# A change to a kernel

A Trainium2 kernel in Tile for eight cores. Each change is traced through the code before it is run; then its result is given, and at the end why.

## The inputs

From the reference program:

~~~python
D_MODEL = 1024
BATCH = 1
SEQ = 512
DEPTH = 1
N_MIXERS = 3
HEAD_DIM = 64
N_HEADS = D_MODEL // HEAD_DIM
Q_DIM = N_HEADS * HEAD_DIM
Q_BLOCK = 128
ALIBI_MAX = 8.0
NORM_EPS = 1e-6
NEG_BIG = -1e30
FORCE_SCORE = 1e4
NSA_KV_HEADS = 4
NSA_GROUP = N_HEADS // NSA_KV_HEADS
NSA_KV_DIM = NSA_KV_HEADS * HEAD_DIM
CMP_BLOCK = 32
CMP_STRIDE = 16
CMP_HIDDEN = 256
SEL_BLOCK = 64
N_SELECT = 16
NSA_WINDOW = 512
NSA_IN = Q_DIM + 6 * NSA_KV_DIM + 3 * N_HEADS
SWA_KV_HEADS = 2
SWA_GROUP = N_HEADS // SWA_KV_HEADS
SWA_KV_DIM = SWA_KV_HEADS * HEAD_DIM
SWA_WINDOW = 128
SWA_IN = Q_DIM + 2 * SWA_KV_DIM
FOX_HEADS = N_HEADS
FOX_IN = 3 * Q_DIM + FOX_HEADS
D_FF = 2816
CONV_WIDTH = 3
N_NSA_LAYERS = (DEPTH - 0 + N_MIXERS - 1) // N_MIXERS
N_SWA_LAYERS = (DEPTH - 1 + N_MIXERS - 1) // N_MIXERS
N_FOX_LAYERS = (DEPTH - 2 + N_MIXERS - 1) // N_MIXERS
kernel_name = 'hybrid_nsa_swa_fox_convglu'
_drawn_inputs = setup_float32
def setup_float32(seed: int = 0) -> dict:
    key = jax.random.key(0)
    k = jax.random.split(key, 20)
    def dense(kk, shape, fan_in):
        return jax.random.normal(kk, shape, jnp.float32) * fan_in ** -0.5
    def gain(kk, shape):
        return 1.0 + 0.05 * jax.random.normal(kk, shape, jnp.float32)
    return {
        'x': jax.random.normal(k[0], (BATCH, SEQ, D_MODEL), jnp.float32),
        'attn_norm': gain(k[1], (DEPTH, D_MODEL)),
        'mlp_norm': gain(k[2], (DEPTH, D_MODEL)),
        'final_norm': gain(k[3], (D_MODEL,)),
        'nsa_w_in': dense(k[4], (N_NSA_LAYERS, D_MODEL, NSA_IN), D_MODEL),
        'nsa_cmp_pos': 0.1 * jax.random.normal(k[5], (N_NSA_LAYERS, 2, CMP_BLOCK, HEAD_DIM), jnp.float32),
        'nsa_cmp_w1': dense(k[6], (N_NSA_LAYERS, 2, CMP_BLOCK * HEAD_DIM, CMP_HIDDEN), CMP_BLOCK * HEAD_DIM),
        'nsa_cmp_w2': dense(k[7], (N_NSA_LAYERS, 2, CMP_HIDDEN, HEAD_DIM), CMP_HIDDEN),
        'nsa_w_out': dense(k[8], (N_NSA_LAYERS, Q_DIM, D_MODEL), Q_DIM),
        'swa_w_in': dense(k[9], (N_SWA_LAYERS, D_MODEL, SWA_IN), D_MODEL),
        'swa_sinks': 0.5 * jax.random.normal(k[10], (N_SWA_LAYERS, N_HEADS), jnp.float32),
        'swa_w_out': dense(k[11], (N_SWA_LAYERS, Q_DIM, D_MODEL), Q_DIM),
        'fox_w_in': dense(k[12], (N_FOX_LAYERS, D_MODEL, FOX_IN), D_MODEL),
        'fox_f_bias': jax.random.uniform(k[13], (N_FOX_LAYERS, FOX_HEADS), jnp.float32, minval=2.0, maxval=5.0),
        'fox_w_out': dense(k[14], (N_FOX_LAYERS, Q_DIM, D_MODEL), Q_DIM),
        'mlp_w_up': dense(k[15], (DEPTH, D_MODEL, 2 * D_FF), D_MODEL),
        'mlp_conv_w': dense(k[16], (DEPTH, CONV_WIDTH, 2 * D_FF), CONV_WIDTH),
        'mlp_conv_b': 0.02 * jax.random.normal(k[17], (DEPTH, 2 * D_FF), jnp.float32),
        'mlp_w_down': dense(k[18], (DEPTH, D_FF, D_MODEL), D_FF),
    }
def setup_float32(seed=0):
    import zlib
    import numpy as np
    out = dict(_drawn_inputs(seed))
    spreads = {}
    factors = {'mlp_conv_b': 4.121}
    for name, (base, spread) in spreads.items():
        noise = np.random.default_rng([zlib.crc32(name.encode()), seed]).standard_normal(out[name].shape)
        drawn = base * np.exp(spread * noise) if base else spread * noise
        out[name] = __import__('jax').numpy.asarray(drawn.astype(out[name].dtype))
    for name, factor in factors.items():
        out[name] = (out[name] * factor).astype(out[name].dtype)
    return out
def setup_inputs():
    return {k: jnp.asarray(v).astype(jnp.bfloat16) for k, v in setup_float32(0).items()}
~~~

## The kernel

This version passes the check below.

~~~python
import numpy as np
import ml_dtypes
import concourse.bass as bass
from concourse import mybir
from concourse.libnrt import TRN2_NUM_CORES_PER_NODE, PhysicalAddress, get_dma_mask_from_physical
from concourse.libnrt import physical_to_logical_core_id
BF = mybir.dt.bfloat16
F32 = mybir.dt.float32
AF = mybir.ActivationFunctionType
ALU = mybir.AluOpType
AX = mybir.AxisListType
GROUPS = [list(range(8))]
T = 512
D = 1024
KT = 8
BIG = 1.0e30
EPS = 1e-6
FF = 2816
FC = 352
CH = (128, 128, 96)
def input_shard_spec():
    return {
        "nsa_cmp_pos": (None, "hbm", None, None),
        "nsa_cmp_w1": (None, "hbm", None, None),
        "nsa_cmp_w2": (None, "hbm", None, None),
    }
def kernel(tc, ins, outs):
    nc = tc.nc
    out = outs[0]
    bf = ml_dtypes.bfloat16
    slopes = (2.0 ** (-8.0 * np.arange(1, 17) / 16)).astype(np.float32)
    c_slope = nc.inline_tensor(np.broadcast_to(slopes, (128, 16)).copy(), name="c_slope")
    wv = ins["nsa_w_in"][0].rearrange("(k p) c -> p k c", p=128)
    xin = ins["x"][0]
    with tc.sbuf_pool(name="sb", bufs=1) as sb, tc.psum_pool(name="ps", bufs=1) as pp, \
            tc.sbuf_pool(name="wk", bufs=4) as wkp:
        NB = {"st": 5, "o": 2, "a": 1}
        E = mybir.EngineType
        def bank(shape, name, tag, dt=F32):
            return pp.tile(shape, dt, name=name, tag=tag, bufs=NB[tag])
        cg = sb.tile([128, 8, 96], BF, name="cg")
        oA = sb.tile([128, 8, 64], BF, name="oA")
        hg0 = sb.tile([128, 8, 4, 64], BF, name="hg0")
        hg1 = [sb.tile([128, 8, 2, 64], BF, name=f"hg1_{c}") for c in range(2)]
        ags = [sb.tile([128, 8, 64], BF, name=f"ag{j}") for j in range(3)]
        rbg = sb.tile([128, 8, 64], F32, name="rbg")
        fg = [sb.tile([128, 7, 256], BF, name=f"fg{p}") for p in range(2)]
        xt = sb.tile([128, 4, D], BF, name="xt")
        xv = xin.rearrange("(i p) d -> p i d", p=128)
        par = sb.tile([16, 128], BF, name="par")
        nc.sync.dma_start(out=par[0:8, :], in_=ins["attn_norm"][0].rearrange("(k p) -> k p", p=128))
        for i in range(4):
            eng = nc.scalar if i % 2 == 0 else nc.sync
            eng.dma_start(out=xt[:, i, :], in_=xv[:, i, :])
        pid = nc.sync.partition_id()
        grp = pid // 2
        kv = pid % 2
        pool_pid = nc.gpsimd.partition_id()
        pgrp = pool_pid // 2
        wu_kv = sb.tile([128, KT, 2, 64], BF, name="wu_kv")
        wq = sb.tile([128, KT, 128], BF, name="wq")
        wkk = sb.tile([128, KT, 2, 64], BF, name="wkk")
        wvg = sb.tile([128, KT, 134], BF, name="wvg")
        nc.sync.dma_start(out=wu_kv[:, :, 0, :], in_=wv[:, :, bass.ds(grp * 64 + kv * 256 + 1024, 64)])
        nc.sync.dma_start(out=wq[:], in_=wv[:, :, bass.ds(pid * 128, 128)])
        nc.sync.dma_start(out=wkk[:, :, 0, :], in_=wv[:, :, bass.ds(grp * 64 + 1536, 64)])
        nc.sync.dma_start(out=wkk[:, :, 1, :], in_=wv[:, :, bass.ds(grp * 64 + 2048, 64)])
        nc.sync.dma_start(out=wvg[:, :, 0:64], in_=wv[:, :, bass.ds(grp * 64 + 1792, 64)])
        nc.sync.dma_start(out=wvg[:, :, 64:128], in_=wv[:, :, bass.ds(grp * 64 + 2304, 64)])
        nc.sync.dma_start(out=wvg[:, :, 128:134], in_=wv[:, :, bass.ds(pid * 6 + 2560, 6)])
        w1 = sb.tile([128, 16, 256], BF, name="w1")
        w1v = ins["nsa_cmp_w1"][0, 0].rearrange("(a i d) h -> a d i h", a=2, d=64)
        for a in range(2):
            nc.sync.dma_start(out=w1[a * 64:(a + 1) * 64, :, :], in_=w1v[a])
        xo = sb.tile([64, D], BF, name="xo")
        nc.sync.dma_start(out=xo[:], in_=xin[bass.ds(pid * 64, 64), :])
        cpar = sb.tile([8, FC], BF, name="cpar")
        for s in range(2):
            off = pid * FC + s * FF
            nc.sync.dma_start(out=cpar[4 * s:4 * s + 3, :], in_=ins["mlp_conv_w"][0][:, bass.ds(off, FC)])
            nc.sync.dma_start(out=cpar[4 * s + 3:4 * s + 4, :], in_=ins["mlp_conv_b"][0:1, bass.ds(off, FC)])
        gf = sb.tile([128, 512], BF, name="gf")
        for s in range(2):
            nc.sync.dma_start(out=gf[s * 64:(s + 1) * 64, :],
                              in_=ins["final_norm"][s * 512:(s + 1) * 512].partition_broadcast(64))
        wo = sb.tile([128, KT, D], BF, name="wo")
        wov = ins["nsa_w_out"][0].rearrange("(k p) c -> p k c", p=128)
        def load_wo(q):
            nc.sync.dma_start(out=wo[:, 2 * q:2 * q + 2, :], in_=wov[:, 2 * q:2 * q + 2, :])
        load_wo(0)
        load_wo(1)
        load_wo(2)
        wup = sb.tile([128, KT, 2, FC], BF, name="wup")
        wupv = ins["mlp_w_up"][0].rearrange("(k p) c -> p k c", p=128)
        wd = sb.tile([128, 3, KT, D], BF, name="wd")
        wdv = ins["mlp_w_down"][0].rearrange("(r c) d -> c r d", r=8)
        def load_wup(q, s):
            nc.sync.dma_start(out=wup[:, 4 * q:4 * q + 4, s, :],
                              in_=wupv[:, 4 * q:4 * q + 4, bass.ds(pid * FC + s * FF, FC)])
        load_wup(0, 0)
        def load_wd(j, q0, q1):
            n = CH[j]
            nc.sync.dma_start(out=wd[0:n, j, q0:q1, :], in_=wdv[j * 128:j * 128 + n, q0:q1, :])
        def gate(dst, src):
            nc.gpsimd.tensor_copy(dst, src)
        with tc.manual_schedule(engines={E.PE, E.Activation, E.DVE, E.Pool}):
            eps = sb.tile([128, 1], F32, name="eps")
            ones = sb.tile([128, 512], BF, name="ones")
            nc.vector.memset(ones[:], 1.0)
            ident = sb.tile([128, 128], BF, name="ident")
            cs16 = sb.tile([128, 16], F32, name="cs16")
            nc.gpsimd.dma_start(out=cs16[:], in_=c_slope[:, :])
            nc.gpsimd.affine_select(ident[:], ones[:, 0:128], pattern=[[-1, 128]], compare_op=ALU.is_equal, fill=0.0,
                                    base=0, channel_multiplier=1)
            nc.vector.memset(eps[:], EPS)
            nident = sb.tile([128, 128], BF, name="nident")
            warm = sb.tile([128, 4], F32, name="warm")
            nc.scalar.activation(warm[:, 0:1], eps[:], AF.Sqrt)
            scr = bank([128, 512], "scr", "o")
            for _ in range(6):
                nc.tensor.matmul(scr[:], ones[:, 0:128], ones[:], start=True, stop=True)
            V = sb.tile([128, 4, 2, 65], BF, name="V")
            nc.vector.memset(V[:], 1.0)
            qz = sb.tile([128, 2, T], BF, name="qz")
            nc.vector.memset(qz[64:128, 0, :], 0.0)
            nc.vector.memset(qz[0:64, 1, :], 0.0)
            prm = sb.tile([128, 16], F32, name="prm")
            p_ps = bank([128, 16], "p_ps", "a", BF)
            nc.tensor.transpose(p_ps[:, 0:8], par[0:8, :], ident[0:8, 0:8])
            dist = sb.tile([128, 512], F32, name="dist")
            nc.gpsimd.iota(dist[:], pattern=[[-1, 512]], base=384, channel_multiplier=0,
                           allow_small_or_imprecise_dtypes=True)
            kpos = sb.tile([128, 4], F32, name="kpos")
            nc.gpsimd.iota(kpos[:], pattern=[[-128, 4]], base=0, channel_multiplier=1,
                           allow_small_or_imprecise_dtypes=True)
            slope = sb.tile([128, 2], F32, name="slope")
            nb = sb.tile([128, 2, 512], F32, name="nb")
            kb4 = sb.tile([128, 2, 4], F32, name="kb4")
            distc = sb.tile([128, 4, 32], F32, name="distc")
            nc.gpsimd.iota(distc[:], pattern=[[128, 4], [-16, 32]], base=-31, channel_multiplier=1,
                           allow_small_or_imprecise_dtypes=True)
            nc.gpsimd.dma_start(out=par[8:16, :], in_=ins["mlp_norm"][0].rearrange("(k p) -> k p", p=128))
            pos_t = sb.tile([16, 2, 64], BF, name="pos_t")
            nc.gpsimd.dma_start(out=pos_t[:], in_=ins["nsa_cmp_pos"][0, 0].rearrange("(a i) d -> i a d", a=2))
            w2 = sb.tile([128, 2, 2, 64], BF, name="w2")
            w2v = ins["nsa_cmp_w2"][0, 0].rearrange("(c p) d -> p c d", p=128)
            nc.gpsimd.dma_start(out=w2[:, :, 0, :], in_=w2v)
            nmask = sb.tile([128, 128], BF, name="nmask")
            nc.gpsimd.memset(nmask[:], 0.0)
            nc.gpsimd.affine_select(nmask[:], nmask[:], pattern=[[-1, 128]], compare_op=ALU.is_ge, fill=-BIG,
                                    base=0, channel_multiplier=1)
            maskT = sb.tile([128, 4, 128], BF, name="maskT")
            nc.gpsimd.memset(maskT[:], 0.0)
            nc.gpsimd.affine_select(maskT[:], maskT[:], pattern=[[0, 4], [1, 128]], compare_op=ALU.is_ge, fill=BIG,
                                    base=0, channel_multiplier=-1)
            permt = sb.tile([128, 128], BF, name="permt")
            nc.gpsimd.tensor_copy(permt[:, 0:64], ident[:, 64:128])
            nc.gpsimd.tensor_copy(permt[:, 64:128], ident[:, 0:64])
            blk = sb.tile([128, 16, 32], BF, name="blk")
            nc.gpsimd.memset(blk[:], 0.0)
            nbc = sb.tile([128, 4, 2, 32], F32, name="nbc")
            cu = sb.tile([128, 96], BF, name="cu")
            vc = sb.tile([64, 2, 64], BF, name="vc")
            pairf = sb.tile([128, 128], F32, name="pairf")
            cd = [[sb.tile([128, T], BF, name=f"cd{q}_{n}") for n in range(2)] for q in range(2)]
            for q in range(2):
                for n in range(2):
                    nc.gpsimd.memset(cd[q][n][:, 0:2], 0.0)
        with tc.collective(replica_groups=GROUPS,
                           shared_outs=[cg[:], oA[:], hg0[:], hg1[0][:], hg1[1][:], rbg[:]] + [a[:] for a in ags] + [f[:] for f in fg],
                           sems=13) as cc:
            order = tc.manual_schedule(engines={E.PE, E.Activation, E.DVE, E.Pool})
            order.__enter__()
            sem_cg, sem_oa, sem_h0, sem_h1, sem_h2, sem_a0, sem_a1, sem_a2, sem_rb, *sem_f = cc.sems
            nc.gpsimd.tensor_copy(slope[:], cs16[:, bass.ds(pool_pid * 2, 2)])
            nc.gpsimd.tensor_copy(wu_kv[:, :, 1, :], wu_kv[:, :, 0, :])
            nc.gpsimd.memset(cu[:], 0.0)
            nc.gpsimd.memset(vc[:], 0.0)
            nc.gpsimd.tensor_copy(w2[:, :, 1, :], w2[:, :, 0, :])
            ss = sb.tile([128, 4], F32, name="ss")
            rs = sb.tile([128, 4], F32, name="rs")
            rs2 = sb.tile([128, 2, 4], BF, name="rs2")
            hT = sb.tile([128, KT, T], BF, name="hT")
            hps = [bank([128, 4, 256], f"hps{n}", "st", BF) for n in range(4)]
            def square(i):
                if i == 1:
                    junk = wkp.tile([128, D], BF, name="junkv", tag="jj", bufs=3)
                    nc.vector.tensor_tensor_reduce(junk[:], xt[:, i, :], xt[:, i, :], scale=1.0, scalar=0.0,
                                                   op0=ALU.mult, op1=ALU.add, accum_out=ss[:, i:i + 1])
                else:
                    junk = wkp.tile([128, D], BF, name="junk", tag="jj", bufs=3)
                    nc.scalar.activation(junk[:], xt[:, i, :], AF.Square, accum_out=ss[:, i:i + 1])
            def evac(k, half, eng):
                dst = hT[:, k, half * 256:half * 256 + 256]
                src = hps[2 * half + k // 4][:, k % 4, :]
                if eng == 0:
                    nc.vector.tensor_scalar(dst, src, prm[:, k:k + 1], None, op0=ALU.mult)
                else:
                    nc.scalar.activation(dst, src, AF.Copy, scale=prm[:, k:k + 1])
            def root(half):
                sl = slice(2 * half, 2 * half + 2)
                nc.scalar.activation(rs[:, sl], ss[:, sl], AF.Sqrt, bias=eps[:], scale=1.0 / D)
            def rstd(half):
                sl = slice(2 * half, 2 * half + 2)
                nc.vector.reciprocal(rs[:, sl], rs[:, sl])
                nc.vector.tensor_copy(rs2[:, 0, sl], rs[:, sl])
                nc.vector.tensor_tensor(rs2[:, 1, sl], rs[:, sl], rs2[:, 0, sl], op=ALU.subtract)
            rb = sb.tile([128, T], F32, name="rb")
            def rb_mm(half):
                ps = bank([128, 256], "rb_ps", "o")
                for i in range(2):
                    for v in range(2):
                        nc.tensor.matmul(ps[:, i * 128:(i + 1) * 128],
                                         rs2[:, v, 2 * half + i:2 * half + i + 1].to_broadcast([128, 128]),
                                         ident[:], start=(v == 0), stop=(v == 1))
                return ps
            for half in range(2):
                for i in (2 * half, 2 * half + 1):
                    for k in range(KT):
                        nc.tensor.transpose(hps[2 * half + k // 4][:, k % 4, (i % 2) * 128:(i % 2) * 128 + 128],
                                            xt[:, i, k * 128:(k + 1) * 128], ident[:])
            square(0)
            square(1)
            nc.vector.tensor_copy(prm[:, 0:8], p_ps[:, 0:8])
            square(2)
            root(0)
            for k in range(4):
                evac(k, 0, 0)
            for k in (6, 7):
                evac(k, 0, 1)
            square(3)
            root(1)
            for k in (4, 5):
                evac(k, 0, 0)
            rstd(0)
            for k in range(4):
                evac(k, 1, 0)
            rstd(1)
            nc.vector.tensor_scalar(nident[:], ident[:], -1.0, None, op0=ALU.mult)
            def proj(ps, w, half, k0=0, k1=KT):
                for k in range(k0, k1):
                    nc.tensor.matmul(ps, w(k), hT[:, k, half * 256:half * 256 + 256], start=(k == 0), stop=(k == KT - 1))
            wu_of = lambda k: wu_kv[:, k].rearrange("p a d -> p (a d)")
            wq_of = lambda k: wq[:, k]
            wk_of = lambda k: wkk[:, k].rearrange("p a d -> p (a d)")
            k1 = sb.tile([128, T], BF, name="k1")
            k2 = sb.tile([128, T], BF, name="k2")
            def q_out(ps, half):
                sl = slice(half * 256, half * 256 + 256)
                for h in range(2):
                    p0, p1 = h * 64, h * 64 + 64
                    nc.vector.scalar_tensor_tensor(qz[p0:p1, h, sl], ps[p0:p1, :], -0.125, rb[p0:p1, sl],
                                                   op0=ALU.mult, op1=ALU.mult)
            def k_out(ps, half):
                sl = slice(half * 256, half * 256 + 256)
                nc.vector.tensor_tensor(k1[:, sl], ps[:], rb[:, sl], op=ALU.mult)
            def k_swap(half):
                sl = slice(half * 256, half * 256 + 256)
                ps = bank([128, 256], "k2_ps", "o")
                nc.tensor.matmul(ps[:], permt[:], k1[:, sl], start=True, stop=True)
                nc.scalar.activation(k2[:, sl], ps[:], AF.Copy)
            u_ps = bank([128, T], "u_ps", "a")
            proj(u_ps[:, 0:256], wu_of, 0)
            rb0_ps = rb_mm(0)
            nc.scalar.activation(rb[:, 0:256], rb0_ps[:], AF.Copy)
            for k in range(4, KT):
                evac(k, 1, 1)
            qa_ps = bank([128, 256], "qa_ps", "st")
            proj(qa_ps[:], wq_of, 0)
            q_out(qa_ps, 0)
            for h in range(2):
                nc.vector.tensor_scalar(nb[:, h, 256:512], dist[:, 256:512], slope[:, h:h + 1], None, op0=ALU.mult)
                nc.gpsimd.affine_select(nb[:, h, 384:512], nb[:, h, 384:512], pattern=[[-1, 128]],
                                        compare_op=ALU.is_ge, fill=BIG, base=0, channel_multiplier=1)
            proj(u_ps[:, 256:512], wu_of, 1, 0, 4)
            ka_ps = bank([128, 256], "ka_ps", "st")
            proj(ka_ps[:], wk_of, 0)
            k_out(ka_ps, 0)
            pos_ps = bank([128, 16], "pos_ps", "o", BF)
            nc.tensor.transpose(pos_ps[:], pos_t[:].rearrange("i a d -> i (a d)"), ident[0:16, 0:16])
            posT = sb.tile([128, 16], F32, name="posT")
            rb1_ps = rb_mm(1)
            nc.scalar.activation(rb[:, 256:512], rb1_ps[:], AF.Copy)
            proj(u_ps[:, 256:512], wu_of, 1, 4, 8)
            gt = sb.tile([128, 4, 2, 3], F32, name="gt")
            nmt = sb.tile([128, 4, 4], BF, name="nmt")
            PTs = {}
            UN = ((0, 0), (1, 1), (0, 1), (1, 0))
            def mx(i, u):
                W = 128 * (i + 1)
                h, b = UN[u]
                kk = k1 if h == b else k2
                s_ps = bank([128, T], "s_ps", "st")
                nc.tensor.matmul(s_ps[:, 0:W], qz[:, h, i * 128:(i + 1) * 128], kk[:, 0:W], start=True, stop=True)
                jk = wkp.tile([128, T], BF, name="jk", bufs=2)
                nc.vector.tensor_tensor_reduce(jk[:, 0:W], s_ps[:, 0:W], nb[:, h, 512 - W:512], scale=1.0,
                                               scalar=BIG, op0=ALU.add, op1=ALU.min,
                                               accum_out=nmt[:, i, 2 * h + b:2 * h + b + 1])
            nmk = {i: sb.tile([128, 4, 128], BF, name=f"nmk{i}") for i in (2, 3)}
            def masked(i, eng):
                eng.tensor_tensor(nmk[i][:], nmask[:].unsqueeze(1).to_broadcast([128, 4, 128]),
                                  nmt[:, i].unsqueeze(2).to_broadcast([128, 4, 128]), op=ALU.add)
            def prob(i, dd):
                t_ps = bank([128, 4, 128], "t_ps", "st")
                kb = i - dd
                by_pe = dd == 0 and i < 2
                if by_pe:
                    nc.tensor.matmul(t_ps[:], ident[:], maskT[:], start=True, stop=False, skip_group_check=True)
                for n, (h, b) in enumerate(UN):
                    kk = k1 if h == b else k2
                    nc.tensor.matmul(t_ps[:, 2 * h + b, :], kk[:, kb * 128:(kb + 1) * 128],
                                     qz[:, h, i * 128:(i + 1) * 128], start=(n == 0 and not by_pe), stop=False,
                                     skip_group_check=True)
                for u in range(4):
                    nc.tensor.matmul(t_ps[:, u, :],
                                     nmk[i][:, u] if dd == 0 and not by_pe else nmt[:, i, u:u + 1].to_broadcast([128, 128]), nident[:],
                                     start=False, stop=True, skip_group_check=True)
                for h in range(2):
                    PT = wkp.tile([128, 2, 128], BF, name="PT", bufs=20)
                    nc.scalar.activation(PT[:], t_ps[:, 2 * h:2 * h + 2], AF.Exp, bias=kb4[:, h, dd:dd + 1], scale=-1.0)
                    PTs[i, h, dd] = PT
            def some(o_ps, i, dd, first, last):
                for h in range(2):
                    for b in range(2):
                        nc.tensor.matmul(o_ps[:, 2 * h + b, :], PTs[i, h, dd][:, b, :], V[:, i - dd, b, :],
                                         start=(first and h == 0 and b == 0), stop=last, skip_group_check=True)
            def values(i, tag="o"):
                o_ps = bank([128, 4, 65], "o_ps", tag)
                for dd in range(i + 1):
                    some(o_ps, i, dd, dd == 0, dd == i)
                return o_ps
            def scaled(o_ps, i):
                rc = wkp.tile([128, 2, 2], F32, name="rc")
                on = wkp.tile([128, 2, 2, 64], BF, name="on")
                nc.vector.reciprocal(rc[:].rearrange("p h b -> p (h b)"), o_ps[:, :, 64])
                yield on
                nc.vector.tensor_tensor(rc[:], rc[:], gt[:, i, :, 1:3], op=ALU.mult)
                yield on
                nc.vector.tensor_tensor(on[:].rearrange("p b h d -> p h b d"),
                                        o_ps[:, :, 0:64].rearrange("p (h b) d -> p h b d", h=2),
                                        rc[:].unsqueeze(3).to_broadcast([128, 2, 2, 64]), op=ALU.mult)
                yield on
            def back(on, i):
                ps, o = OT[i]
                for b in range(2):
                    nc.tensor.matmul(ps[:, o:o + 128], on[:, b].rearrange("p h d -> p (h d)"), ident[:],
                                     start=False, stop=(b == 1), skip_group_check=True)
            def vproj(i):
                v_ps = bank([128, 134], "v_ps", "o")
                for k in range(KT):
                    nc.tensor.matmul(v_ps[:], hT[:, k, i * 128:(i + 1) * 128], wvg[:, k, :],
                                     start=(k == 0), stop=(k == KT - 1))
                src = v_ps[:, 0:128].rearrange("p (b d) -> p b d", b=2)
                g = gt[:, i].rearrange("p h b -> p (h b)")
                if i < 2:
                    nc.scalar.activation(V[:, i, :, 0:64], src, AF.Copy, scale=rs[:, i:i + 1])
                    nc.scalar.activation(g, v_ps[:, 128:134], AF.Copy, scale=rsh[:, i:i + 1])
                else:
                    nc.vector.tensor_scalar(V[:, i, :, 0:64], src, rs[:, i:i + 1], None, op0=ALU.mult)
                    nc.vector.tensor_scalar(g, v_ps[:, 128:134], rsh[:, i:i + 1], None, op0=ALU.mult)
            def dummies(n, rhs, w=512):
                w_ps = bank([128, 512], "w_ps", "st")
                for _ in range(n):
                    nc.tensor.matmul(w_ps[:, 0:w], ones[:, 0:128], rhs, start=True, stop=True)
            rsh = sb.tile([128, 4], F32, name="rsh")
            mx(1, 0)
            mx(1, 1)
            k_swap(0)
            nc.scalar.activation(warm[:, 1:2], rs[:, 3:4], AF.Exp, scale=0.0)
            mx(0, 0)
            mx(0, 1)
            for h in range(2):
                nc.scalar.activation(nb[:, h, 0:256], dist[:, 0:256], AF.Copy, scale=slope[:, h:h + 1])
                nc.scalar.activation(kb4[:, h, :], kpos[:], AF.Copy, scale=slope[:, h:h + 1])
            nc.vector.tensor_copy(posT[:], pos_ps[:])
            us = sb.tile([128, T], BF, name="us")
            nc.vector.tensor_tensor(us[:], u_ps[:], rb[:], op=ALU.mult)
            qb_ps = bank([128, 256], "qb_ps", "st")
            proj(qb_ps[:], wq_of, 1, 0, 4)
            nc.gpsimd.tensor_scalar(rsh[:], rs[:], 0.5, None, op0=ALU.mult)
            vproj(0)
            mx(1, 2)
            mx(1, 3)
            proj(qb_ps[:], wq_of, 1, 4, 8)
            for a in (1, 0):
                p0, p1 = a * 64, a * 64 + 64
                (nc.vector, nc.gpsimd)[a].tensor_tensor(
                    blk[p0:p1, :, 0:31],
                    us[p0:p1, 16 * a:16 * a + 496].rearrange("p (n i) -> p i n", i=16),
                    posT[p0:p1, :].unsqueeze(2).to_broadcast([64, 16, 31]), op=ALU.add)
            q_out(qb_ps, 1)
            kb_ps = bank([128, 256], "kb_ps", "o")
            proj(kb_ps[:], wk_of, 1)
            k_out(kb_ps, 1)
            mx(0, 2)
            mx(0, 3)
            for h in range(2):
                nc.scalar.activation(nbc[:, :, h, :], distc[:], AF.Copy, scale=slope[:, h:h + 1])
                nc.gpsimd.affine_select(nbc[:, :, h, :], nbc[:, :, h, :], pattern=[[128, 4], [-16, 32]],
                                        compare_op=ALU.is_ge, fill=BIG, base=-31, channel_multiplier=1)
            c_ps = bank([128, 2, 32], "c_ps", "a")
            for hc in range(2):
                for i in range(16):
                    nc.tensor.matmul(c_ps[:, hc, :], w1[:, i, hc * 128:(hc + 1) * 128], blk[:, i, :],
                                     start=(i == 0), stop=(i == 15))
            cx = sb.tile([128, 2, 32], F32, name="cx")
            cin = sb.tile([128, 2, 32], F32, name="cin")
            nc.scalar.activation(cin[:], c_ps[:], AF.Square)
            nc.scalar.activation(cx[:], c_ps[:], AF.Copy)
            nc.gpsimd.tensor_scalar(cin[:], cin[:], 0.044715, 1.0, op0=ALU.mult, op1=ALU.add)
            nc.gpsimd.tensor_tensor(cin[:], cin[:], cx[:], op=ALU.mult)
            mx(3, 0)
            k_swap(1)
            mx(3, 1)
            nc.scalar.activation(cin[:], cin[:], AF.Tanh, scale=0.7978845608028654)
            prob(1, 1)
            gl = sb.tile([128, 2, 2, 32], BF, name="gl")
            for a in range(2):
                nc.vector.scalar_tensor_tensor(gl[:, :, a, :], cin[:], 1.0, cx[:], op0=ALU.add, op1=ALU.mult)
            mx(3, 2)
            mx(3, 3)
            vproj(1)
            kv_ps = bank([128, 96], "kv_ps", "a")
            for hc in range(2):
                nc.tensor.matmul(kv_ps[:, 0:32], w2[:, hc].rearrange("p a d -> p (a d)"), gl[:, hc, 0, :],
                                 start=(hc == 0), stop=(hc == 1))
            for hc in range(2):
                nc.tensor.matmul(kv_ps[0:64, 32:96], gl[:, hc].rearrange("p a n -> p (a n)"), w2[:, hc, 0, :],
                                 start=(hc == 0), stop=(hc == 1))
            nc.scalar.activation(cu[:, 0:32], kv_ps[:, 0:32], AF.Copy, scale=0.5)
            nc.scalar.activation(cu[0:64, 32:96], kv_ps[0:64, 32:96], AF.Copy, scale=0.5)
            prob(1, 0)
            mx(2, 0)
            mx(2, 1)
            prob(0, 0)
            mx(2, 2)
            prob(3, 1)
            inc = cc.remote_dma_broadcast_einops(cg[:], cu[:], remote_sem=sem_cg, repeat="R p f -> S p R f")
            gate(wo[0:1, 6:8, 0:1], cu[0:1, 0:2].unsqueeze(2))
            gate(wup[0:1, 0:4, 1, 0:1], cu[0:1, 0:4].unsqueeze(2))
            gate(wup[0:1, 4:8, :, 0:1], cu[0:1, 0:8].rearrange("p (a b c) -> p a b c", a=4, b=2))
            gate(wd[0:1, 0, 0:5, 0:1], cu[0:1, 0:5].unsqueeze(2))
            load_wo(3)
            load_wup(0, 1)
            load_wup(1, 0)
            load_wup(1, 1)
            load_wd(0, 0, 2)
            load_wd(0, 2, 4)
            load_wd(0, 4, 5)
            masked(3, nc.gpsimd)
            mx(2, 3)
            cc.wait_inc(sem_cg, inc, acquire=[cg[:]])
            kc = sb.tile([128, 32], BF, name="kc")
            nc.gpsimd.tensor_copy(kc[:], cg[:, bass.ds(pgrp * 2, 1), 0:32].rearrange("p a f -> p (a f)"))
            masked(2, nc.gpsimd)
            for a in range(2):
                nc.gpsimd.tensor_copy(vc[a * 32:a * 32 + 32, a, :],
                                      cg[a * 32:a * 32 + 32, bass.ds(pgrp * 2 + 1, 1), 32:96].rearrange("p a f -> p (a f)"))
            prob(3, 2)
            tcm = sb.tile([128, 8, 32], F32, name="tcm")
            pcf = sb.tile([128, 8, 32], F32, name="pcf")
            pcb = sb.tile([128, 8, 32], BF, name="pcb")
            ncm = sb.tile([128, 8], F32, name="ncm")
            scm = sb.tile([128, 8], F32, name="scm")
            sc_ps = bank([128, 8, 32], "sc_ps", "a")
            for i in range(4):
                for h in range(2):
                    nc.tensor.matmul(sc_ps[:, 2 * i + h, :], qz[:, h, i * 128:(i + 1) * 128], kc[:],
                                     start=True, stop=True)
            nc.vector.tensor_tensor(tcm[:], sc_ps[:], nbc[:].rearrange("p i h n -> p (i h) n"), op=ALU.add)
            nc.vector.tensor_reduce(ncm[:], tcm[:], axis=AX.X, op=ALU.min)
            vproj(2)
            nc.vector.tensor_scalar(ncm[:], ncm[:], 0.1 * BIG, None, op0=ALU.min)
            prob(3, 3)
            nc.vector.tensor_tensor(tcm[:], tcm[:], ncm[:].unsqueeze(2).to_broadcast([128, 8, 32]), op=ALU.subtract)
            vproj(3)
            nc.scalar.activation(pcf[:], tcm[:], AF.Exp, scale=-1.0)
            nc.scalar.activation(gt[:], gt[:], AF.Tanh)
            nc.gpsimd.tensor_scalar(gt[:], gt[:], 1.0, 0.5, op0=ALU.add, op1=ALU.mult)
            prob(3, 0)
            s1 = scaled(values(1, "st"), 1)
            s0 = scaled(values(0, "st"), 0)
            nc.vector.tensor_reduce(scm[:], pcf[:], axis=AX.X, op=ALU.add)
            next(s1)
            nc.vector.tensor_scalar(scm[:], scm[:], 1e-30, None, op0=ALU.max)
            next(s0)
            nc.vector.reciprocal(scm[:], scm[:])
            prob(2, 1)
            next(s1)
            next(s0)
            nc.vector.tensor_tensor(scm[:].rearrange("p (i h) -> p i h", h=2), scm[:].rearrange("p (i h) -> p i h", h=2),
                                    gt[:, :, :, 0], op=ALU.mult)
            nc.vector.tensor_tensor(pcb[:], pcf[:], scm[:].unsqueeze(2).to_broadcast([128, 8, 32]), op=ALU.mult)
            nc.gpsimd.tensor_tensor(pairf[:], ident[:], permt[:], op=ALU.add)
            on1 = next(s1)
            on0 = next(s0)
            prob(2, 2)
            prob(2, 0)
            pc_ps = bank([64, T], "pc_ps", "a", BF)
            for i in range(4):
                nc.tensor.transpose(pc_ps[:, i * 128:(i + 1) * 128],
                                    pcb[:, 2 * i:2 * i + 2].rearrange("p h n -> p (h n)"), ident[:])
            pcT = sb.tile([64, T], BF, name="pcT")
            nc.vector.tensor_copy(pcT[:], pc_ps[:])
            s3 = scaled(values(3), 3)
            o2 = bank([128, 4, 65], "o_ps", "o")
            some(o2, 2, 1, True, False)
            next(s3)
            next(s3)
            on3 = next(s3)
            some(o2, 2, 2, False, False)
            some(o2, 2, 0, False, True)
            oT = sb.tile([128, T], BF, name="oT")
            OA = bank([128, 384], "oTa", "st")
            OB = bank([128, 128], "oTb", "st")
            OT = {0: (OA, 0), 1: (OA, 128), 3: (OA, 256), 2: (OB, 0)}
            vcs = vc[:].rearrange("p h d -> p (h d)")
            nc.tensor.matmul(OA[:, 0:256], vcs, pcT[:, 0:256], start=True, stop=False, skip_group_check=True)
            nc.tensor.matmul(OA[:, 256:384], vcs, pcT[:, 384:512], start=False, stop=False, skip_group_check=True)
            nc.tensor.matmul(OB[:], vcs, pcT[:, 256:384], start=True, stop=False, skip_group_check=True)
            back(on1, 1)
            back(on0, 0)
            s2 = scaled(o2, 2)
            next(s2)
            next(s2)
            back(on3, 3)
            nc.scalar.activation(oT[:, 0:256], OA[:, 0:256], AF.Copy)
            on2 = next(s2)
            nc.scalar.activation(oT[:, 384:512], OA[:, 256:384], AF.Copy)
            dummies(1, ones[:, 0:256], 256)
            back(on2, 2)
            nc.vector.tensor_copy(oT[:, 256:384], OB[:])
            dummies(2, ones[:])
            inc = cc.remote_dma_broadcast_einops(oA[:], oT[:].rearrange("p (s t) -> p s t", s=8), remote_sem=sem_oa,
                                                 rearrange="R p S f -> S p R f")
            gate(wd[0:1, 0, 5:7, 0:1], oT[0:1, 0:2].unsqueeze(2))
            load_wd(0, 5, 6)
            load_wd(0, 6, 7)
            cc.wait_inc(sem_oa, inc, acquire=[oA[:]])
            nc.scalar.activation(warm[:, 2:3], pcf[:, 0, 0:1], AF.Sqrt, bias=eps[:], scale=0.0)
            p3_ps = bank([128, 16], "p3_ps", "o", BF)
            nc.tensor.transpose(p3_ps[:], par[:], ident[0:16, 0:16])
            nc.vector.tensor_copy(prm[:, 8:16], p3_ps[:, 8:16])
            p2_ps = bank([128, 3, 8], "p2_ps", "o", BF)
            for j in range(3):
                nc.tensor.transpose(p2_ps[0:CH[j], j, :], cpar[:, j * 128:j * 128 + CH[j]], ident[0:8, 0:8])
            cprm = sb.tile([128, 3, 8], F32, name="cprm")
            nc.vector.tensor_copy(cprm[:, 0:2], p2_ps[:, 0:2])
            nc.vector.tensor_copy(cprm[0:96, 2], p2_ps[0:96, 2])
            dtap = sb.tile([96, 3, 96], BF, name="dtap")
            for q in range(3):
                nc.gpsimd.tensor_scalar(dtap[:, q, :], ident[0:96, 0:96], cprm[0:96, 2, q:q + 1], None, op0=ALU.mult)
            xt_ps = [bank([128, 256], f"xt{b}", "ao"[b]) for b in range(2)]
            def onto_xt(b, w, lhs, start=False, stop=False, c0=0, c1=256):
                for s in range(2):
                    nc.tensor.matmul(xt_ps[b][s * 64:s * 64 + 64, c0:c1], lhs,
                                     w(slice(s * 512 + b * 256 + c0, s * 512 + b * 256 + c1)),
                                     start=start, stop=stop, skip_group_check=True)
            for b in range(2):
                onto_xt(b, lambda c: xo[:, c], ident[0:64, 0:64], start=True)
            dummies(1, oT[:])
            def sums_of(nm):
                sx = sb.tile([128, 2], F32, name=nm + "_s")
                jf = sb.tile([128, 2, 256], BF, name=nm + "_j")
                for b in (1, 0):
                    nc.scalar.activation(jf[:, b], xt_ps[b][:], AF.Square, accum_out=sx[:, b:b + 1])
                    yield sx
            def rstd_of(nm, sx):
                rx = sb.tile([128, 1], F32, name=nm + "_r")
                rx_ps = bank([128, 1], nm + "_ps", "o")
                for b in (1, 0):
                    nc.tensor.matmul(rx_ps[:], pairf[:], sx[:, b:b + 1], start=(b == 1), stop=(b == 0))
                nc.scalar.activation(rx[:], rx_ps[:], AF.Sqrt, bias=eps[:], scale=1.0 / D)
                nc.vector.reciprocal(rx[:], rx[:])
                return rx
            xs = sb.tile([128, 512], BF, name="xs")
            h2 = [sb.tile([128, 4, 64], BF, name=f"h2_{p}") for p in range(2)]
            gn = prm[:, 8:16].rearrange("p (s q c) -> p q c s", s=2, q=2)
            def onto_heads(p, R0, R1, c0=0, c1=256):
                for R in range(R0, R1):
                    onto_xt(p, lambda c: wo[:, R, c], oA[:, R, :], c0=c0, c1=c1)
            def send_h2(p, c0, c1, dst, sem):
                n = c1 - c0
                hp = bank([128, n, 2, 64], "hp", "st", BF)
                for c in range(n):
                    k = 2 * p + c0 + c
                    nc.tensor.transpose(hp[:, c].rearrange("p s t -> p (s t)"), xs[:, k * 128:(k + 1) * 128], ident[:])
                src = h2[p][:, 2 * c0:2 * c1]
                nc.vector.tensor_tensor(src.rearrange("p (c s) t -> p c s t", c=n), hp[:],
                                        gn[:, p, c0:c1].unsqueeze(3).to_broadcast([128, n, 2, 64]), op=ALU.mult)
                return cc.remote_dma_broadcast_einops(dst[:], src, remote_sem=sem, repeat="R p c t -> S p R c t")
            onto_heads(1, 0, 8, 0, 128)
            nc.scalar.activation(xs[:, 256:384], xt_ps[1][:, 0:128], AF.Copy)
            onto_heads(0, 0, 4)
            inc1 = send_h2(1, 0, 1, hg1[0], sem_h1)
            onto_heads(1, 0, 8, 128, 256)
            nc.scalar.activation(xs[:, 384:512], xt_ps[1][:, 128:256], AF.Copy)
            onto_heads(0, 4, 8)
            inc2 = send_h2(1, 1, 2, hg1[1], sem_h2)
            sq2 = sums_of("r2")
            sx2 = next(sq2)
            nc.scalar.activation(xs[:, 0:256], xt_ps[0][:], AF.Copy)
            next(sq2)
            rbx_ps = bank([128, 64], "rbx_ps", "st")
            rbx = sb.tile([128, 64], F32, name="rbx")
            def rbx_mm(b):
                nc.tensor.matmul(rbx_ps[:], sx2[:, b:b + 1].to_broadcast([128, 128]), pairf[:, 0:64],
                                 start=(b == 1), stop=(b == 0))
            rbx_mm(1)
            inc0 = send_h2(0, 0, 2, hg0, sem_h0)
            cc.wait_inc(sem_h1, inc1, acquire=[hg1[0][:]])
            cc.wait_inc(sem_h2, inc2, acquire=[hg1[1][:]])
            us_ = {}
            def up(j, s, p, cs=(0, 1)):
                n = CH[j]
                if p == 1 and cs[0] == 0:
                    us_[j, s] = bank([128, T], f"u{s}", "st")
                for c in cs:
                    src = hg0[:, :, 2 * c:2 * c + 2] if p == 0 else hg1[c][:]
                    for s8 in range(2):
                        nc.tensor.matmul(us_[j, s][0:n, :], wup[:, 4 * s8 + 2 * p + c, s, j * 128:j * 128 + n],
                                         src[:, :, s8, :], start=(p == 1 and c == 0 and s8 == 0),
                                         stop=(p == 0 and c == 1 and s8 == 1))
            up(0, 1, 1, (0,))
            rbx_mm(0)
            up(0, 0, 1, (0,))
            for s in (1, 0):
                up(0, s, 1, (1,))
            nc.scalar.activation(rbx[:], rbx_ps[:], AF.Sqrt, bias=eps[:], scale=1.0 / D)
            nc.vector.reciprocal(rbx[:], rbx[:])
            incr = cc.remote_dma_broadcast_einops(rbg[:], rbx[:], remote_sem=sem_rb, repeat="R p t -> S p R t")
            gate(wd[0:1, 0, 7:8, 0:1], rbx[0:1, 0:1].unsqueeze(2))
            gate(wd[0:1, 1, 0:8, 0:1], rbx[0:1, 0:8].unsqueeze(2))
            gate(wd[0:1, 2, 0:2, 0:1], rbx[0:1, 0:2].unsqueeze(2))
            load_wd(0, 7, 8)
            load_wd(1, 0, 2)
            load_wd(1, 2, 4)
            load_wd(1, 4, 6)
            load_wd(1, 6, 8)
            load_wd(2, 0, 2)
            nc.scalar.activation(warm[:, 3:4], rbx[:, 0:1], AF.Silu)
            cc.wait_inc(sem_h0, inc0, acquire=[hg0[:]])
            cc.wait_inc(sem_rb, incr, acquire=[rbg[:]])
            incs = []
            def taps(j, s):
                n = CH[j]
                return [cprm[0:n, j, 4 * s + q:4 * s + q + 1] for q in range(4)]
            uns, cvs, sgs, acs = {}, {}, {}, {}
            def scale(j, s, t0=0, t1=T):
                n = CH[j]
                if t0 == 0:
                    uns[j, s] = wkp.tile([128, T], BF, name="un", bufs=2)
                nc.vector.tensor_tensor(uns[j, s][0:n, t0:t1], us_[j, s][0:n, t0:t1],
                                        rbg[0:n].rearrange("p r t -> p (r t)")[:, t0:t1], op=ALU.mult)
            def conv_a(j, s):
                n = CH[j]
                w = taps(j, s)
                un = uns[j, s]
                cvs[j, s] = wkp.tile([128, T], BF, name="cv", bufs=4)
                nc.scalar.activation(cd[1][s][0:n, 1:T], un[0:n, 0:T - 1], AF.Copy, scale=w[1])
                nc.gpsimd.tensor_scalar(cd[0][s][0:n, 2:T], un[0:n, 0:T - 2], w[0], None, op0=ALU.mult)
                nc.vector.tensor_scalar(cvs[j, s][0:n, :], un[0:n, :], w[2], w[3], op0=ALU.mult, op1=ALU.add)
            def conv_b(j, s):
                n = CH[j]
                c = cvs[j, s]
                for q in (1, 0):
                    nc.vector.tensor_tensor(c[0:n, :], c[0:n, :], cd[q][s][0:n, :], op=ALU.add)
                if s == 1:
                    sgs[j] = wkp.tile([128, D], BF, name="sg", tag="jj", bufs=3)
                    nc.scalar.activation(sgs[j][0:n, 0:T], c[0:n, :], AF.Silu)
            def conv_pe(t0, t1):
                un = uns[2, 0]
                ps = bank([96, t1 - t0], "cps", "st")
                for q in (2, 1, 0):
                    a = max(0, t0 - 2 + q)
                    o = a + 2 - q - t0
                    nc.tensor.matmul(ps[:, o:], dtap[:, q, :], un[0:96, a:t1 - 2 + q], start=(q == 2), stop=(q == 0),
                                     skip_group_check=True)
                return ps
            def send(j):
                n = CH[j]
                inc = cc.remote_dma_broadcast_einops(ags[j][0:n], acs[j][0:n], remote_sem=(sem_a0, sem_a1, sem_a2)[j],
                                                     rearrange="R p S f -> S p R f")
                incs.append(inc)
            def glu(j):
                n = CH[j]
                acs[j] = wkp.tile([128, 8, 64], BF, name="ac", bufs=3)
                nc.vector.tensor_tensor(acs[j][0:n].rearrange("p s t -> p (s t)"), sgs[j][0:n, 0:T], cvs[j, 0][0:n, :],
                                        op=ALU.mult)
                send(j)
            for s in (1, 0):
                up(0, s, 0)
            scale(0, 1)
            conv_a(0, 1)
            scale(0, 0)
            conv_a(0, 0)
            conv_b(0, 1)
            for s in (1, 0):
                for p in (1, 0):
                    up(1, s, p)
            scale(1, 1)
            conv_a(1, 1)
            conv_b(0, 0)
            glu(0)
            gate(wd[0:1, 2, 2:6, 0:1], acs[0][0:1, 0:4, 0:1])
            load_wd(2, 2, 4)
            load_wd(2, 4, 6)
            scale(1, 0)
            conv_a(1, 0)
            conv_b(1, 1)
            up(2, 1, 1)
            up(2, 1, 0)
            up(2, 0, 1)
            scale(2, 1)
            conv_a(2, 1)
            up(2, 0, 0)
            conv_b(1, 0)
            glu(1)
            gate(wd[0:1, 2, 6:8, 0:1], acs[1][0:1, 0:2, 0:1])
            load_wd(2, 6, 8)
            acs[2] = wkp.tile([128, 8, 64], BF, name="ac", bufs=3)
            def down(j, b, R0, R1):
                n = CH[j]
                for R in range(R0, R1):
                    onto_xt(b, lambda c: wd[0:n, j, R, c], ags[j][0:n, R, :], stop=(j == 2 and R == 7))
            cc.wait_inc(sem_a0, incs[0], acquire=[ags[0][:]])
            down(0, 1, 0, 8)
            down(0, 0, 0, 4)
            for hf in range(2):
                scale(2, 0, 256 * hf, 256 * hf + 256)
            conv_b(2, 1)
            v_half = [conv_pe(256 * hf, 256 * hf + 256) for hf in range(2)]
            for hf in range(2):
                nc.vector.scalar_tensor_tensor(acs[2][0:96, 4 * hf:4 * hf + 4].rearrange("p s t -> p (s t)"),
                                               v_half[hf][:], taps(2, 0)[3], sgs[2][0:96, 256 * hf:256 * hf + 256],
                                               op0=ALU.add, op1=ALU.mult)
            send(2)
            ac = acs[2]
            down(0, 0, 4, 8)
            for j in (1, 2):
                cc.wait_inc((sem_a0, sem_a1, sem_a2)[j], incs[j], acquire=[ags[j][:]])
                for b in (1, 0):
                    down(j, b, 0, 8)
            wsq = sb.tile([96, 1], F32, name="wsq")
            nc.scalar.activation(wsq[:], ac[0:96, 0, 0:1], AF.Sqrt, bias=eps[0:96, :], scale=0.0)
            sq3 = sums_of("r3")
            sx = next(sq3)
            next(sq3)
            xgf = sb.tile([128, 256], F32, name="xgf")
            nc.vector.tensor_tensor(xgf[:], xt_ps[0][:], gf[:, 0:256], op=ALU.mult)
            r3 = rstd_of("r3", sx)
            fo = sb.tile([128, 2, 256], BF, name="fo")
            for p in range(2):
                if p == 0:
                    nc.vector.tensor_scalar(fo[:, p, :], xgf[:], r3[:], None, op0=ALU.mult)
                else:
                    nc.vector.scalar_tensor_tensor(fo[:, p, :], xt_ps[1][:], r3[:], gf[:, 256:512], op0=ALU.mult,
                                                   op1=ALU.mult)
            order.__exit__(None, None, None)
            ov = out[0].rearrange("(r t) (h q c) -> h q t r c", r=8, h=2, q=2)
            quarters = [(p, h) for p in range(2) for h in range(2)]
            def rows(ap, h):
                return ap[h * 64:h * 64 + 64]
            for arm in tc.SwitchCoreId([E.Pool, E.SP], n=TRN2_NUM_CORES_PER_NODE):
                first = int(arm) - int(arm) % 8
                rank = {physical_to_logical_core_id(c, arm.node_id_4) % 8: c for c in range(first, first + 8)}
                dst = rank[0]
                mask = {r: get_dma_mask_from_physical(rank[r], dst) for r in range(1, 8)}
                me = arm.logical % 8
                if me == 0:
                    total = sum(bin(m).count("1") for m in mask.values())
                    for h in range(2):
                        nc.sync.dma_start(out=out[0, 0:64, h * 512:(h + 1) * 512],
                                          in_=rows(fo, h).rearrange("p q c -> p (q c)"))
                    for n, (p, h) in enumerate(quarters):
                        cc.wait_inc(sem_f[n], total, acquire=[rows(fg[p], h)])
                        nc.sync.dma_start(out=ov[h, p, :, 1:8], in_=rows(fg[p], h))
                else:
                    pa = PhysicalAddress.from_phys(dst, node_id=arm.node_id_4)
                    for n, (p, h) in enumerate(quarters):
                        cc.remote_dma(rows(fg[p], h)[:, me - 1], rows(fo, h)[:, p], remote_sem=sem_f[n], pid=pa.pnc,
                                      routing_id=pa.rid, dma_engine_mask=mask[me])
~~~

## The check

Each version is built for the chip and then run in the instruction-level simulator with its race detector on. The run must end, and the outputs must be finite and agree with the reference within bounds. A version can fail by a data race, a semaphore race, a deadlock, NaN or inf, wrong values, a read of memory that it has not written, or a refusal by the build. The simulator fills memory that was never written with NaN and refuses most reads of bytes that still belong to an earlier tile. Tile gives a tile its slot at its first write; tiles of one tag take their slots in the order in which the code first writes them, while other ready work may be reordered; a deadlock over slots is found when the kernel is built.

## Change 1, to the kernel above

~~~diff
--- before.py
+++ after.py
@@ -57,11 +57,11 @@
         kv = pid % 2
         pool_pid = nc.gpsimd.partition_id()
         pgrp = pool_pid // 2
-        wu_kv = sb.tile([128, KT, 2, 64], BF, name="wu_kv")
+        wu_kv = sb.tile([128, KT, 64], BF, name="wu_kv")
         wq = sb.tile([128, KT, 128], BF, name="wq")
         wkk = sb.tile([128, KT, 2, 64], BF, name="wkk")
         wvg = sb.tile([128, KT, 134], BF, name="wvg")
-        nc.sync.dma_start(out=wu_kv[:, :, 0, :], in_=wv[:, :, bass.ds(grp * 64 + kv * 256 + 1024, 64)])
+        nc.sync.dma_start(out=wu_kv[:], in_=wv[:, :, bass.ds(grp * 64 + kv * 256 + 1024, 64)])
         nc.sync.dma_start(out=wq[:], in_=wv[:, :, bass.ds(pid * 128, 128)])
         nc.sync.dma_start(out=wkk[:, :, 0, :], in_=wv[:, :, bass.ds(grp * 64 + 1536, 64)])
         nc.sync.dma_start(out=wkk[:, :, 1, :], in_=wv[:, :, bass.ds(grp * 64 + 2048, 64)])
@@ -173,7 +173,6 @@
             order.__enter__()
             sem_cg, sem_oa, sem_h0, sem_h1, sem_h2, sem_a0, sem_a1, sem_a2, sem_rb, *sem_f = cc.sems
             nc.gpsimd.tensor_copy(slope[:], cs16[:, bass.ds(pool_pid * 2, 2)])
-            nc.gpsimd.tensor_copy(wu_kv[:, :, 1, :], wu_kv[:, :, 0, :])
             nc.gpsimd.memset(cu[:], 0.0)
             nc.gpsimd.memset(vc[:], 0.0)
             nc.gpsimd.tensor_copy(w2[:, :, 1, :], w2[:, :, 0, :])
@@ -230,9 +229,9 @@
                 evac(k, 0, 1)
             square(3)
             root(1)
+            rstd(0)
             for k in (4, 5):
                 evac(k, 0, 0)
-            rstd(0)
             for k in range(4):
                 evac(k, 1, 0)
             rstd(1)
@@ -240,7 +239,7 @@
             def proj(ps, w, half, k0=0, k1=KT):
                 for k in range(k0, k1):
                     nc.tensor.matmul(ps, w(k), hT[:, k, half * 256:half * 256 + 256], start=(k == 0), stop=(k == KT - 1))
-            wu_of = lambda k: wu_kv[:, k].rearrange("p a d -> p (a d)")
+            wu_of = lambda k: wu_kv[:, k].unsqueeze(1).to_broadcast([128, 2, 64])
             wq_of = lambda k: wq[:, k]
             wk_of = lambda k: wkk[:, k].rearrange("p a d -> p (a d)")
             k1 = sb.tile([128, T], BF, name="k1")
@@ -281,7 +280,6 @@
             posT = sb.tile([128, 16], F32, name="posT")
             rb1_ps = rb_mm(1)
             nc.scalar.activation(rb[:, 256:512], rb1_ps[:], AF.Copy)
-            proj(u_ps[:, 256:512], wu_of, 1, 4, 8)
             gt = sb.tile([128, 4, 2, 3], F32, name="gt")
             nmt = sb.tile([128, 4, 4], BF, name="nmt")
             PTs = {}
@@ -366,6 +364,7 @@
             mx(1, 0)
             mx(1, 1)
             k_swap(0)
+            proj(u_ps[:, 256:512], wu_of, 1, 4, 8)
             nc.scalar.activation(warm[:, 1:2], rs[:, 3:4], AF.Exp, scale=0.0)
             mx(0, 0)
             mx(0, 1)
~~~

### Trace

1. The hunks in order.
   - `wu_kv` shrinks from `[128, KT, 2, 64]` to `[128, KT, 64]`; its DMA now fills the whole tile.
   - The Pool copy `wu_kv[:, :, 1, :]` from `wu_kv[:, :, 0, :]` is removed.
   - `rstd(0)` moves ahead of `evac(4,0,0)` and `evac(5,0,0)` on DVE.
   - `wu_of` becomes `wu_kv[:, k].unsqueeze(1).to_broadcast([128, 2, 64])`, a stationary operand with a zero step.
   - `proj(u_ps[:, 256:512], wu_of, 1, 4, 8)` moves on PE from after `rb_mm(1)` to after `k_swap(0)`, past `mx(1,0)` and `mx(1,1)`.

2. Weights tile. The DMA source `wv[:, :, bass.ds(..., 64)]` is [128, 8, 64], equal to `wu_kv[:]`. All 512 elements per partition are written. The only other reader was the removed copy, and no other line names `wu_kv`. The tile falls from 2048 to 1024 bytes per partition, so space shrinks. PE now depends on the DMA itself instead of the Pool copy; Tile derives that edge from the access.

3. Is the broadcast operand legal as lhsT? `wu_kv[:, k]` is [128, 64]; unsqueezed it is [128, 1, 64], broadcast to [128, 2, 64]: partition step one row, then [0, 2], [1, 64]. The Trainium skill's SBUF page says dim 0 alone carries partitions and later dims are element steps, which a zero step satisfies. The kernel already uses `rs2[...].to_broadcast([128, 128])` as lhsT in `rb_mm`, a zero step, and a multi-dim moving operand `src[:, :, s8, :]` in `up`. The open point is a three-dimensional stationary operand: the old `wu_of` flattened with rearrange, which a zero-step pair cannot do. The matmul must then count 128 columns from 2 x 64 and match `u_ps[:, 0:256]`, with 128 partitions. No printed line feeds lhsT in three dimensions; `w2[:, hc].rearrange` and `vcs` flatten as well, and `blk` and `ags` slices are two-dimensional. The skill's layout of `step_elem`/`num_elem` pairs holds such a pattern, and its FWL range includes step 0 in the columns. The two-level pattern is legal in the ISA, but the builder's shape check lies outside the printed lines.

4. Values. Column a*64+d of the stationary is `wu_kv[:, k, d]` for a = 0 and 1, the same duplicate the Pool copy made. `u_ps` partitions 64 to 127 repeat 0 to 63, as `blk` needs.

5. Does moved `rstd(0)` read early? It reads `rs[:, 0:2]`, written by `root(0)` on Activation, which comes after `square(2)` and before `evac(6,0,1)`. `root(0)` needs `ss[:, 0:2]` from `square(0)` on ACT and `square(1)` on DVE, both earlier. `root(1)` writes only columns 2 and 3. No cycle: ACT `root(0)` does not wait on `evac(4)` or `evac(5)`. `rs2` columns 0 and 1 feed `rb_mm(0)`, later on PE.

6. Moved projection: accumulation. `u_ps` is one [128, 512] fp32 bank, tag "a". `proj(u_ps[:, 0:256])` opens and stops with k=0..7. Second half k=0..3 starts with `start=True` at k=0, clearing bits across the bank, but the first half is already complete, so its data stay. Matmuls k=4..7 then add where bits are set in columns 256:512. Between the two parts, does any matmul clear that bank? `ka_ps` and `s_ps` are "st"; `pos_ps`, `rb1_ps`, `k2_ps` are "o". None takes the single "a" slot; the next "a" tile is `c_ps`, later. The group stays intact.

7. Readers of `u_ps`. `us` is computed from `u_ps[:]` on DVE after `posT`, after the new position in the code. `proj(u_ps..., 4, 8)` comes before that, so all eight k are in.

8. Slots and PE order. Before the new place PE issues `mx(1,0)`, `mx(1,1)`, `k_swap(0)`. `mx(1,0)` needs `qz`, `k1` halves 0 and `nb[:, 0, 256:512]`; none needs `u_ps`. The "st" tiles through there: `hps` 0-3, `qa_ps`, `ka_ps`, `s_ps`, `s_ps`, five slots. `s_ps` first takes the slots of `hps[1]` and `hps[2]`; `hps[2]` is freed by `evac(k,1,0)`, DVE. `evac(4..7, 1, 1)` on ACT reads `hps[3]` before `k2`'s copy on ACT, and its sources are long transposed. Tag order is unchanged since the moved block allocates nothing. `k2_ps` takes "o" with two slots: `pos_ps` must be released by `posT`'s DVE copy, after `mx(1,1)` in DVE order.

9. Check that "o" chain: scr, `rb0_ps`, `pos_ps`, `rb1_ps`, `k2_ps`. `k2_ps` reuses `pos_ps`'s slot, freed by `nc.vector.tensor_copy(posT[:], pos_ps[:])`, which follows `mx(0,0)` and `mx(0,1)` on DVE. Those need PE matmuls written after `k_swap(0)`. 

10. Step 9 needs correction. `rb1_ps` is released by the ACT copy into `rb[:, 256:512]`, written before `k_swap(0)`, so a free "o" slot comes to `k2_ps` from there; `pos_ps` keeps the other until `posT`. The path through `rb1_ps` does not pass through the moved projection. `us` waits for the projection on DVE, and the projection waits for `hT` half 1, written by `evac(k,1,*)` earlier on DVE and ACT, for the `wu_kv` DMA, and on PE for its place behind `mx(1,0)`, `mx(1,1)` and `k_swap(0)`. No cycle is added.

11. Removed waits. The Pool copy also made Pool wait for the `wu_kv` DMA; the later Pool items (`cu`, `vc` memsets, `w2` copy) touch other tiles with their own edges.

12. Weighing. Data, accumulation, slot order and dependencies close. The riskiest access is the three-dimensional zero-step stationary operand; the ISA's pattern pairs close it, with builder shape handling the remaining doubt. The forecast is a pass.

Verdict before the run: it passes the check (chance of passing: 83 in 100).

### Result

The version was refused by the build.

~~~text
AssertionError: matmul: the stationary operand (lhsT) lowers to [[512, 128], [0, 2], [1, 64]], which must be a [K, M] pattern with exactly one free dimension (got 3 dims including the partition dim); slice or rearrange lhsT so its free dims merge (the compiler back end: "RHS AP can only have one free dimension")
~~~

## Trying a fix

The refused operand is `wu_of(k)`. Its pairs are `[512, 128]`, the 8 x 64 row of the shrunk `wu_kv` over 128 partitions, then `[0, 2]` and `[1, 64]` from `unsqueeze(1).to_broadcast([128, 2, 64])`. A zero step over a 64-element run cannot merge into one free dimension, and the new `wu_of` line sets this off. Step 3 raised this open point, then weighed it as a pass. The broadcasts in `rb_mm` and `prob` merge into `[0, 128]`, so they are sound. The repair must feed 64 plain columns and still fill both partition halves of `u_ps`. Running `proj` once per half keeps the small tile and the removed Pool copy; a second copy in SBUF would undo the shrink.

~~~diff
--- before.py
+++ after.py
@@ -240,5 +240,5 @@
                 for k in range(k0, k1):
                     nc.tensor.matmul(ps, w(k), hT[:, k, half * 256:half * 256 + 256], start=(k == 0), stop=(k == KT - 1))
-            wu_of = lambda k: wu_kv[:, k].unsqueeze(1).to_broadcast([128, 2, 64])
+            wu_of = lambda k: wu_kv[:, k]
             wq_of = lambda k: wq[:, k]
             wk_of = lambda k: wkk[:, k].rearrange("p a d -> p (a d)")
@@ -260,5 +260,6 @@
                 nc.scalar.activation(k2[:, sl], ps[:], AF.Copy)
             u_ps = bank([128, T], "u_ps", "a")
-            proj(u_ps[:, 0:256], wu_of, 0)
+            for a in range(2):
+                proj(u_ps[a * 64:a * 64 + 64, 0:256], wu_of, 0)
             rb0_ps = rb_mm(0)
             nc.scalar.activation(rb[:, 0:256], rb0_ps[:], AF.Copy)
@@ -272,5 +273,5 @@
                 nc.gpsimd.affine_select(nb[:, h, 384:512], nb[:, h, 384:512], pattern=[[-1, 128]],
                                         compare_op=ALU.is_ge, fill=BIG, base=0, channel_multiplier=1)
-            proj(u_ps[:, 256:512], wu_of, 1, 0, 4)
+            proj(u_ps[0:64, 256:512], wu_of, 1, 0, 4)
             ka_ps = bank([128, 256], "ka_ps", "st")
             proj(ka_ps[:], wk_of, 0)
@@ -365,5 +366,6 @@
             mx(1, 1)
             k_swap(0)
-            proj(u_ps[:, 256:512], wu_of, 1, 4, 8)
+            proj(u_ps[0:64, 256:512], wu_of, 1, 4, 8)
+            proj(u_ps[64:128, 256:512], wu_of, 1)
             nc.scalar.activation(warm[:, 1:2], rs[:, 3:4], AF.Exp, scale=0.0)
             mx(0, 0)
~~~

Each stationary operand is now [128, 64] with one free dimension. `onto_xt` already writes partitions 64 to 127 from 64 columns. The new risk is accumulation in the one `u_ps` bank: the four groups run one after another, each stopped before the next starts, and a start clears only bits. Projection matmuls into `u_ps` rise from 16 to 32. No tile is added, and `us` still follows every write. A hidden fault in the moved `rstd(0)` seems unlikely, so a pass is expected. Chance of passing: 90 in 100.

The patched version passed the check.

The run confirms the cure: the build takes the 64-column operand, and the values agree; the patched version was not run on a chip. It keeps the smaller tile and the removed Pool copy, at the price of 16 more matmuls. "Step 3 raised this open point, then weighed it as a pass" is false: step 12 weighs it. "must feed 64 plain columns" is too strong, since 128 stored columns also merge. No printed place needs the same mend.

## Why change 1 failed

The deciding rule is in the refusal itself: a stationary operand needs a [K, M] pattern with exactly one free dimension. Before the change, the Pool copy stored the second 64 columns beside the first, so `rearrange("p a d -> p (a d)")` merged steps 64 and 1 into one run of 128. The change removed both protections. The passing run also clears the moved `rstd(0)` for the check, and the moved projection in the split form that the patch gives it, though only together with the rest.

On a chip. The build refuses this version, so no program exists and nothing reaches a chip.

The trace in hindsight. Step 3 went wrong. It formed the right pattern and noted that "a three-dimensional stationary operand" appears on no printed line, then step 12 let "the ISA's pattern pairs close it". Nothing supported that, nor step 3's "The two-level pattern is legal in the ISA" for a stationary operand: the SBUF page's later dims describe operands in general, and the FWL column-step range describes one column step, not two nested ones.

The comparison with `rs2[...].to_broadcast([128, 128])` missed that this operand has a single free dimension, [0, 128]. The comparison with `src[:, :, s8, :]` in `up` concerns the moving operand. So does `blk[:, i, :]`, which step 3 lists as if it were an lhsT: in the matmuls into `c_ps` the stationary operand is the `w1` slice.

The printed code pointed the other way: `wk_of`, the old `wu_of`, `w2[:, hc].rearrange("p a d -> p (a d)")`, `gl[:, hc].rearrange("p a n -> p (a n)")` and `vcs` all flatten to one free dimension before serving as lhsT. That is a strong hint rather than a statement of the rule. `onto_xt`, which fills partitions 64 to 127 from a 64-column lhsT, showed the way that the patched version takes.

The end of step 8 and step 9 are false where they make `k2_ps` wait for `pos_ps`'s slot: step 10 rightly gives it the slot that the copy of `rb1_ps` frees.

To carry over. When a change touches a matmul's stationary operand, for instance by putting a zero-step broadcast in place of a copy, write out its [step, count] pairs and check that the free dims merge into one; a step of 0 over a run of 64 does not, while `[0, 128]` alone does.
